# A change to a kernel

A Trainium2 kernel in raw Bass. Each change is traced through the code before it is run; then its result is given, and at the end why.

## The inputs

From the reference program:

~~~python
D_MODEL = 1024
BATCH = 1
SEQ = 256
DEPTH = 1
CONV_A_WIDTH = 512
CONV_A_K = 3
DN_HEADS = 8
DN_DK = 128
DN_DV = 128
DN_CONV_K = 5
CHUNK = 64
DN_QK = DN_HEADS * DN_DK
DN_VW = DN_HEADS * DN_DV
N_BRANCH = 2
D_FF = 2816
N_MOD = 9
EPS = 1e-6
SPLIT_SIZES = (
    CONV_A_WIDTH,
    CONV_A_WIDTH,
    CONV_A_WIDTH,
    2 * DN_QK + DN_VW,
    DN_VW,
    4 * DN_HEADS,
    N_BRANCH * D_MODEL,
)
IN_COLS = sum(SPLIT_SIZES)
SPLIT_OFFSETS = tuple(int(v) for v in np.cumsum(SPLIT_SIZES)[:-1])
DEPTH_2 = 2
N_META = 16
RMS_EPS = 1e-6
D_FF_2 = 4 * D_MODEL
N_EVEN = (DEPTH_2 + 1) // 2
N_ODD = DEPTH_2 // 2
RWKV_HEAD = 64
RWKV_WIDTH = D_MODEL // 2
RWKV_HEADS = RWKV_WIDTH // RWKV_HEAD
DECAY_RANK = 64
ICLR_RANK = 64
GATE_RANK = 128
GN_EPS = RWKV_HEAD * 1e-5
POOL_WIDTH = D_MODEL - RWKV_WIDTH
POOL_WINDOWS = (2, 4, 8, 16)
POOL_GROUPS = len(POOL_WINDOWS)
POOL_GROUP_W = POOL_WIDTH // POOL_GROUPS
EVEN_IN = SHIFT_WIDTH + POOL_WIDTH
DIFF_HEADS = 8
SUBLN_EPS = 1e-5
def setup_inputs(seed=0):
    out = dict(first_inputs(seed))
    for name, value in second_inputs(seed + 1).items():
        if name != "x":
            out[name + "_2"] = value
    return out
def setup_inputs(seed=0):
    import zlib
    import numpy as np
    out = dict(_drawn_inputs(seed))
    spreads = {}
    factors = {'norm_ffn1': 4.367,
     'dn_norm': 35.334,
     'norm_ffn2': 29.41,
     'ev_w_up_2': 2.985,
     'ev_a0_2': 3.246,
     'ev_k_k_2': 102.653,
     'ev_ln_b_2': 3.651,
     'norm_mix': 3.01}
    for name, (base, spread) in spreads.items():
        noise = np.random.default_rng([zlib.crc32(name.encode()), seed]).standard_normal(out[name].shape)
        drawn = base * np.exp(spread * noise) if base else spread * noise
        out[name] = __import__('jax').numpy.asarray(drawn.astype(out[name].dtype))
    for name, factor in factors.items():
        out[name] = (out[name] * factor).astype(out[name].dtype)
    return out
~~~

## The kernel

This version passes the check below. Parts that the changes do not touch are left out, as marked.

~~~python
from contextlib import ExitStack
import numpy as np
import concourse.bass as bass
from concourse import mybir
F32 = mybir.dt.float32
F32R = mybir.dt.float32r
ALU = mybir.AluOpType
ACT = mybir.ActivationFunctionType
AX = mybir.AxisListType
P = 128
D = 1024
DT = D // P
T1 = 256
META = 16
T2 = T1 + META
# ... lines 16 to 19 left out
HEADS = 8
SLAB_K = 8
SLAB_N = 256
RING = 4
# ... lines 24 to 27 left out
LEVELS = 6
# ... lines 29 to 32 left out
RW = 4
# ... lines 34 to 60 left out
    def add(self, sec, between=()):
        sec.r0, sec.s0, sec.o0 = len(self.raw), self.s, self.o
        sec.t0 = self.taken[sec.taker]
# ... lines 64 to 89 left out
        half = w.shape[2] // 2
# ... lines 91 to 100 left out
def by_tiles(name, order):
    def pick(arrays, n, g):
        return tiles_of(arrays[name][0])[:, :, order[n] * SLAB_N:(order[n] + 1) * SLAB_N]
    return pick
# ... lines 105 to 111 stand in the diff
ADA_SLABS, UPFRONT, BESIDE_UP, BESIDE_CA = 36, 8, FF1T, 2
ADA_IN_MIX = (UPFRONT + BESIDE_UP) // 2
ADA_LATE = UPFRONT + BESIDE_UP + BESIDE_CA
# ... lines 115 to 123 left out
    S = {}
    def add(name, pairs, pick, kts=K8, between=(), **kw):
        S[name] = plan.add(Section(name, pairs, kts, pick, **kw), between)
# ... lines 127 to 159 left out
    for r, (sec, n, g) in enumerate(plan.raw):
# ... lines 161 to 164 left out
    half = P // 2
# ... lines 166 to 184 left out
def constants():
# ... lines 186 to 198 left out
    place, cols, at0 = {}, [], 0
# ... lines 200 to 214 left out
def build(nc, t, plan, S, const_cols, place):
    with ExitStack() as ctx:
# ... lines 217 to 226 left out
                def _(sp):
                    nums = sorted(s.num for s in stage_sems)
                    first = nums[0]
                    for a, b in zip(nums, nums[1:] + [None]):
                        if b != a + 1:
                            sp.sem_clear(range(first, a + 1))
                            first = b
# ... lines 234 to 238 left out
        w_hi = sb("w_hi", [P, 2, SLAB_K, SLAB_N], F32R)
        w_lo = sb("w_lo", [P, 2, SLAB_K, SLAB_N], F32R)
# ... lines 241 to 259 left out
        banks = [ctx.enter_context(nc.psum_tensor(f"bank{i}", [P, 512], F32)) for i in range(8)]
        def const(name, rows=P):
            a, b = place[name]
            return cst[0:rows, a:b]
# ... lines 264 to 274 left out
        raw_used = sem("raw_used")
        hi_done = sem("hi_done")
        slab_done = sem("slab_done")
# ... lines 278 to 328 left out
        def following(sec, i, U, u, g, last):
            if g + 1 < sec.g:
                return sec, g + 1, numbers(sec, i, U, u, g + 1)
            if not last:
                return sec, 0, numbers(sec, i, U, u + 1, 0)
            k = order.index(sec) + 1
            return (order[k], 0, numbers(order[k], None, 0, 0, 0)) if k < len(order) else None
        def split_hi(act, nxt):
# ... lines 337 to 339 left out
            kt = sec.kts[g]
# ... lines 341 to 343 left out
        def split_lo(dve, nxt):
            if nxt is None:
                return
            sec, g, (r, r_at, s, s_at, landed) = nxt
            kt = sec.kts[g]
            dve.wait_ge(hi_done, s + 1)
            nc.vector.tensor_tensor(w_lo[:, s_at % 2, 0:kt], raw[:, r_at % RING, 0:kt],
                                    w_hi[:, s_at % 2, 0:kt].bitcast(F32), ALU.subtract).then_inc(raw_used, 1)
# ... lines 352 to 358 left out
        def act_pairs(act, sec, take, peeled=1, ahead=False, whole=True):
# ... lines 360 to 371 left out
        def dve_pairs(dve, sec, take, between=None, ahead=False, whole=True):
# ... lines 373 to 384 left out
        def out_bank(sec, u, j):
            return banks[2 * ((sec.o0 + u) % 2) + j]
# ... lines 387 to 393 stand in the diff
                pe.wait_ge(took[sec.taker], at(i, U, sec.t0 + u + 1))
                if sec.other is not None and (i is None or u < 2):
                    pe.wait_ge(took["act" if sec.taker == "dve" else "dve"], sec.other + min(u + 1, 2))
# ... lines 397 to 402 stand in the diff
                    if lead and lead(u, g):
                        n = lead(u, g)
                        nc.tensor.matmul(banks[5][:, 0:n], w_hi[:, s_at % 2, 0, 0:P], xh[:, 0, 0:n], start=True, stop=True)
                    done = begun if i is None and u == 0 and g == 0 else ()
                    rest = [k for k in range(kt) if k not in done]
# ... lines 408 to 419 left out
                    mm.then_inc(slab_done, 1)
# ... lines 421 to 434 left out
        def dve_ada(dve, blk, b, half, r, r_at, landed, k0=0, k1=KA, odd=stat_odd):
# ... lines 436 to 441 left out
            for k in range(k0, k1):
                src, w = ada_raw[:, r_at % RING, k], c_act[:, KA * half + k:KA * half + k + 1]
                part = odd if k % 2 else even
# ... lines 445 to 483 left out
        class Norm:
# ... lines 485 to 508 left out
            def fold(self, dve, u, sq):
# ... lines 510 to 514 left out
                pair = sq[:, 2 * u - 2:2 * u]
# ... lines 516 to 648 left out
        def joined(x, l, side):
            return x.rearrange("p h (n two b) -> p h n two b", two=2, b=1 << l)[:, :, :, side]
# ... lines 651 to 655 left out
        class Inverse:
# ... lines 657 to 691 left out
            def part(self, x, l, c, side):
# ... lines 693 to 717 left out
            def zero(self, eng, on, l):
                a0 = self.at0
# ... lines 720 to 753 left out
            def begin(self, dve):
                a0, rows = self.at0, slice(0, self.C)
                eye = const("eyes")[rows, 0:self.W][:, None, :].broadcast_to([self.C, self.nh, self.W])
                if a0["yu"]:
                    dve.wait_ge(self.on.yu_ready, a0["yu"])
                    dve.wait_ge(self.on.whole_diag, a0["diag"])
                if not self.first:
                    for c in range(2):
                        nc.vector.tensor_copy(self.x[rows, c, :, 0:self.W], eye)
                        nc.vector.tensor_copy(self.y[rows, c, :, 0:self.W], eye).then_inc(self.on.y_done, 1)
                    return
                half = self.W // 2
                masks = const("levels").rearrange("p (l f n) -> p l f n", l=LEVELS, f=2)
                for c in range(2):
                    y = self.y[rows, c, :, 0:self.W]
                    for r in self.quads:
                        mask = masks[r, 0, self.target, 0:half][:, None, :, None].broadcast_to([self.W, self.nh, half, 1])
                        ins = nc.vector.tensor_tensor(joined(self.y[r, c, :, 0:self.W], 0, self.target), joined(self.a_t[r, c, 0:self.nh, r], 0, self.target), mask, ALU.mult)
                    ins.then_inc(self.on.y_half, 1)
                    nc.vector.tensor_copy(joined(y, 0, self.source), joined(eye, 0, self.source))
                    dve.wait_ge(self.on.y_half, a0["half"] + c + 1)
                    nc.vector.tensor_tensor(joined(y, 0, self.target), joined(eye, 0, self.target), joined(y, 0, self.target), ALU.subtract).then_inc(self.on.y_mid, 1)
# ... lines 776 to 781 stand in the diff
                mask = masks[rows, l, self.flip, 0:half].rearrange("p (n b) -> p n b", b=b)[:, None].broadcast_to([self.C, self.nh, half // b, b])
                for c in range(2):
                    dve.wait_ge(self.on.p_ready, a0["p"] + self.nth(l, c))
                    dve.wait_ge(self.on.p_zero, a0["zero"] + self.nth(l, c))
                    nc.vector.tensor_tensor(joined(self.prod[rows, c, :, 0:self.W], l, self.source), self.by_head(self.p_banks[c], 0, b), mask, ALU.mult).then_inc(self.on.p_done, 1)
            def grow(self, dve, l):
                a0, rows, b = self.at0, slice(0, self.C), 1 << l
                for c in range(2):
                    x, y = self.x[rows, c, :, 0:self.W], self.y[rows, c, :, 0:self.W]
                    part = joined(x, l, self.source)
                    dve.wait_ge(self.on.yu_ready, a0["yu"] + self.nth(l, c))
# ... lines 793 to 797 left out
                    part = joined(y, l, self.target)
                    ins = nc.vector.tensor_tensor(part, part, self.by_head(self.y_banks[c], 0, b), ALU.subtract)
                    if self.turned(l):
                        ins.then_inc(self.on.y_mid, 1)
                        dve.wait_ge(self.on.y_mid, a0["mid"] + 2 * l + c + 1)
                        ins = nc.vector.transpose(x, y)
                    ins.then_inc(self.on.y_done, 1)
# ... lines 805 to 870 left out
        def swiglu(ups, down, gate, norm, then, first=False):
# ... lines 872 to 876 left out
            with ExitStack() as c:
# ... lines 878 to 881 left out
                mid = sb(f"mid{q}", [P, DT, L], c=c)
# ... lines 883 to 886 left out
                with nc.Block() as block:
                    @block.sync
                    def _(sp):
                        if first:
                            opening_sp(sp)
                        load_to(sp, down.r0 + 12 + RING)
                    @block.scalar
                    def _(act):
                        def take(up, n0, i, u, U):
                            n, b = at(i, U, n0 + u), (up.o0 + u) % 2
                            outputs_ready(act, up, i, u, U)
                            nc.scalar.activation(act_out[:, b], out_bank(up, u, 0)[:, 0:L], ACT.Silu).then_inc(gated, 1)
                            taken(act, up, i, u, U)
                            nc.scalar.activation(hid_hi[:, bass.ds(n, 1)], hid[:, b:b + 1], ACT.Copy).then_inc(hid_h, 1)
                        if first:
                            opening_act(act)
                        norm.on_act(act, mid, lambda: split_hi_ahead(act, ups[0]), between_at=5 if first else 0)
                        for up, n0 in zip(ups, first_pair):
                            act_pairs(act, up, lambda i, u, U: take(up, n0, i, u, U), ahead=n0 == 0, whole=up is not ups[-1])
                        split_hi_ahead(act, down)
                        take(ups[-1], first_pair[-1], None, ups[-1].pairs - 1, 0)
                        root_tables(act)
                        def square(i, u, U):
                            taken(act, down, None, u, 0)
                            then.square(act, u, sq)
                        act_pairs(act, down, square, ahead=True)
                    @block.gpsimd
                    def _(pool):
                        def body(i, u, last):
                            n, b = at(i, 2, u), (ups[0].o0 + u) % 2
                            pool.wait_ge(hid_h, n + 1)
                            nc.gpsimd.tensor_tensor(hid_lo[:, bass.ds(n, 1)], hid[:, b:b + 1],
                                                    hid_hi[:, bass.ds(n, 1)].bitcast(F32), ALU.subtract).then_inc(hid_l, 1)
                        each_pair(pool, FF1T, 2, body)
# ... lines 921 to 955 left out
                    def _(pe):
                        def after(i, u, U):
                            blk = (ups[0].ada0 + u) // 2
                            if u % 2:
                                pe_ada(pe, at(i, 2 * U, ups[0].r0 + 2 * u + 1), at(i, U // 2, blk), blk % 2)
                        if first:
                            opening_pe(pe)
                        for up in ups:
                            pe_pairs(pe, up, x1_hi, x1_lo, L, after if up.ada0 else None, norm if up is ups[0] else None, U=4 if up.ada0 else up.pairs,
                                     lead=lambda u, g: (0 if u % 2 or u == 0 else 64) if up.ada0 else (64 if u == 0 else 0), busy=0 if up is not ups[0] else 10 if first else UP_BUSY, busy_bank=5)
                        pe_pairs(pe, down, hid_hi, hid_lo, L, lambda i, u, U: then.total(pe, u - 1, sq) if u else None,
                                 tile_ready=lambda k: pe.wait_ge(hid_l, k + 3))
                        then.total(pe, 3, sq)
# ... lines 969 to 989 left out
        def heads4(bank):
            return bank[:].rearrange("p (h n) -> p h n", h=4)
# ... lines 992 to 1040 left out
        with nc.Block() as block:
            @block.sync
            def _(sp):
                sp.dma_start(w_ba[:], t["w_ba"]).then_inc(small, 16)
                sp.dma_start(heads_row[:], t["heads"]).then_inc(small, 16)
                load_to(sp, S["qkv"].r0 + 12 + RING)
            @block.scalar
            def _(act):
# ... lines 1049 to 1090 left out
                def rows_out(n):
                    act.wait_ge(rows_ready, n + 1)
                    act.wait_ge(end_exp if n in KEYS else kr_done, 1)
                    rows = banks[4 + n % 2][:].rearrange("p (c h n) -> p c h n", c=2, h=2)
# ... lines 1095 to 1286 left out
        a_t = [sb(f"a_t{d}", [P, 2, HEADS, P], c=gdn) for d in range(2)]
# ... lines 1288 to 1300 left out
        STEP_BANKS = {0: ((6, 7),) * 6, 1: ((6, 7), (2, 3), (6, 7), (4, 5), (2, 3), (6, 7))}
# ... lines 1302 to 1304 left out
        with nc.Block() as block:
            @block.sync
            def _(sp):
                load_to(sp, S["gates1"].r0 + 1 + RING)
            @block.tensor
            def _(pe):
                def key_gram(q, bank):
                    c, hh = quarter(q)
                    for k in range(4):
                        kt = kv_t[:, hh + k, c * P:(c + 1) * P]
# ... lines 1315 to 1363 left out
                def step_of(d, n):
                    pair = [banks[b] for b in STEP_BANKS[d][n]]
# ... lines 1366 to 1436 left out
            def _(pool):
                pool.wait_ge(a_done, 4)
                inverse[0].clear(pool)
                inverse[0].on_pool(pool)
                pool.wait_ge(a_done, 8)
                inverse[1].clear(pool)
                inverse[1].on_pool(pool)
# ... lines 1444 to 1609 left out
        yb_hi = sb("yb_hi", [P, HEADS, T1], F32R, fin)
        yb_lo = sb("yb_lo", [P, HEADS, T1], F32R, fin)
# ... lines 1612 to 1615 left out
        z_in, gate_in, z_act, gate_act, yb_done, yb_h, yb_l, m_done, m_h, m_l, tb_done = (
# ... lines 1617 to 1621 left out
        with nc.Block() as block:
            @block.sync
            def _(sp):
                sp.wait_ge(spilled, 16 * 8)
                sp.dma_start(four(zt[:]), stored_tiles(0)).then_inc(z_in, 16)
                sp.dma_start(four(gate[:, 0:DT]), stored_tiles(4)).then_inc(gate_in, 16)
                load_to(sp, S["w_out"].r0 + 4 + RING)
            @block.scalar
            def _(act):
# ... lines 1631 to 1658 left out
                def behind_a(i, u, U):
                    if u == 3:
                        split_hi_ahead(act, S["b_out"])
                    if u in (1, 2):
                        half = u - 1
                        act.wait_ge(yb_done, half + 1)
                        nc.scalar.activation(yb_hi[:, 4 * half:4 * half + 4], o_sum[:, 4 * half:4 * half + 4], ACT.Copy).then_inc(yb_h, 1)
# ... lines 1666 to 1678 left out
            def _(pe):
                def head_sums(i, n, U):
                    pe.wait_ge(on_sq, n + 1)
                    if n >= 2:
                        pe.wait_ge(on_ms, n - 1)
                    out = banks[4 + n % 2][:].rearrange("p (a b) -> p a b", a=2)
                    nc.tensor.matmul(out, const("ones"), osq[:, 2 * (n % 2):2 * (n % 2) + 2], start=True, stop=False)
# ... lines 1686 to 1692 stand in the diff
                norm_ffn2.total(pe, 3, sq_f)
            @block.vector
            def _(dve):
# ... lines 1696 to 1706 left out
                def gated_a(u):
                    outputs_ready(dve, S["a_out"], None, u, 0)
                    dve.wait_ge(gate_act, 1)
                    for j in range(2):
                        k = 2 * u + j
                        ins = nc.vector.tensor_tensor(gate[:, k], gate[:, k], out_bank(S["a_out"], u, j)[:, 0:T1], ALU.mult)
                    ins.then_inc(dve_took, 1)
# ... lines 1714 to 1724 left out
                def low_b(half):
                    hs = slice(4 * half, 4 * half + 4)
                    dve.wait_ge(yb_h, half + 1)
                    nc.vector.tensor_tensor(yb_lo[:, hs], o_sum[:, hs], yb_hi[:, hs].bitcast(F32), ALU.subtract).then_inc(yb_l, 1)
# ... lines 1729 to 1738 stand in the diff
                    outputs_ready(dve, S["b_out"], i, u, U)
                    dve.wait_ge(gate_act, 2)
                    for j in range(2):
                        k = 2 * u + j
                        ins = nc.vector.tensor_tensor(tmp_b[:, u % 2, j], gate[:, DT + k], out_bank(S["b_out"], u, j)[:, 0:T1], ALU.mult)
# ... lines 1744 to 1747 left out
                    nc.vector.tensor_tensor(x1_lo[:, 2 * u:2 * u + 2], merged[:, 2 * u:2 * u + 2], x1_hi[:, 2 * u:2 * u + 2].bitcast(F32), ALU.subtract).then_inc(m_l, 1)
# ... lines 1749 to 1840 left out
        r_t, k_t, v_t = ys[:, 0:4], ys[:, 4:8], ys[:, 8:12]
# ... lines 1842 to 1856 left out
        log_w, log_g, reset, e1, e2, e3, bonus = (sb(n, [P, RW, T2], c=pre) for n in ("log_w", "log_g", "reset", "e1", "e2", "e3", "bonus"))
# ... lines 1858 to 1861 left out
        with nc.Block() as block:
            @block.sync
            def _(sp):
                sp.dma_start(w_up[:], t["ev_ups"][:, 0]).then_inc(q["ev_small"], 16)
                sp.dma_start(g_up[:], t["ev_ups"][:, 1]).then_inc(q["ev_small"], 16)
                load_to(sp, S["ev_u"].r0 + 2 + RING)
            @block.scalar
            def _(act):
# ... lines 1870 to 1905 left out
                def take_u(i, n, U):
                    copy(S["ev_u"], n, SHIFTED + 2 * n)
                    if n == 0:
                        for c in range(3):
                            act.wait_ge(q["vr_mm"], c + 1)
                            C = min(P, T2 - c * P)
# ... lines 1912 to 1917 left out
            def _(dve):
# ... lines 1919 to 1928 left out
                def beside(i, n, U):
# ... lines 1930 to 1943 left out
                    if n == 5:
                        nc.vector.tensor_copy(g_fin[:, :, 0:4], log_g[:, :, 63:T2:64])
                        nc.vector.tensor_copy(g_fin[:, :, 4:5], log_g[:, :, T2 - 1:T2])
                        nc.vector.tensor_tensor(log_w[:], log_g[:], log_w[:], ALU.subtract).then_inc(q["ex"], 1)
# ... lines 1948 to 1953 left out
                    if n == 6:
# ... lines 1955 to 1961 left out
                        ins.then_inc(q["bon"], 1)
# ... lines 1963 to 1968 left out
                link(dve, "dve", nc.vector.tensor_tensor(kk_t[:], kk_t[:], e3[:], ALU.mult))
                link(dve, "dve", nc.vector.scalar_tensor_tensor(out=nb_t[:], in0=kk_t[:], scalar=-1.0, in1=nb_t[:], op0=ALU.mult, op1=ALU.mult))
# ... lines 1971 to 1983 stand in the diff
                    for k in range(RW):
                        ks, out = slice(k * P, (k + 1) * P), banks[4 + k][:, 0:T2]
# ... lines 1986 to 1996 left out
                        if n == 5:
                            pe.wait_ge(q["g_out"], k + 1)
                            pe.wait_ge(q["kk_sq"], 1)
                            nc.tensor.matmul(out, const("halves"), e1[:, k], start=True, stop=True).then_inc(q["kk_sum"], 1)
                def beside_u(i, n, U):
                    if n == 0:
                        pe.wait_ge(q["kk_ms"], 1)
                        pe.wait_ge(q["sh_done"], VAL2 + 1)
                        for c in range(3):
                            C = min(P, T2 - c * P)
# ... lines 2007 to 2017 left out
                pe.wait_ge(act_took, 2 + S["ev_u"].t0 + 1)
# ... lines 2019 to 2021 left out
        rb_at, ak_t, rb_t, rk_t = (sb(n, [P, 2, 2 * RW, P], c=ch) for n in ("rb_at", "ak_t", "rb_t", "rk_t"))
# ... lines 2023 to 2038 left out
        diff, sum_a, sum_b = over_x[:, 0, 0:4], over_x[:, 1, 0:4], over_x[:, 1, 4:8]
        dev = over_hi[:, 0:2 * 512].rearrange("p (c n) -> p c n", c=2)
# ... lines 2041 to 2053 stand in the diff
        POOL_BANKS, POOL_TILES = (6, 7, 2, 3), range(4, 8)
        BEGUN = [(j, k) for j in range(2) for k in POOL_TILES]
        end_cols, end4 = slice(2 * P, T2), lambda x: x.rearrange("p (k n) -> p k n", k=RW)
# ... lines 2057 to 2060 left out
        with nc.Block() as block:
            @block.sync
            def _(sp):
                sp.dma_start(pool_wc[:], t["pool_w"]).then_inc(m["pw"], 16)
            @block.tensor
            def _(pe):
                def gram(x, c, pair):
                    left, right = grams[x]
                    cols, (_, c1) = chunk_cols(c), halves_of(c)
                    for par in range(2):
                        ps = slice(64 * par, 64 * par + 64)
                        for k in range(RW):
                            nc.tensor.matmul(banks[pair[par]][:, k * P:(k + 1) * P], left[ps, k, cols], right[ps, k, cols], start=True, stop=True)
                    for par in range(2):
                        ps = slice(64 * par, 64 * par + 64)
                        for k in range(RW):
                            mm = nc.tensor.matmul(banks[pair[par]][0:64, k * P + 64:(k + 1) * P], hats[c][ps, x % 2, k], right[ps, k, c1], start=True, stop=True)
                        mm.then_inc(m["gr"], 1)
# ... lines 2079 to 2094 left out
                def begin_out(tiles):
                    sec = S["ev_out"]
                    r, _, _, s_at, _ = numbers(sec, None, 0, 0, 0)
# ... lines 2098 to 2107 left out
                def end_sums(n, x):
                    nc.tensor.matmul(banks[7][:, 64 * n:64 * (n + 1)], const("halves"), x, start=True, stop=True).then_inc(m["e_sum"], 1)
                def step_of(c):
                    C, cols = min(P, T2 - c * P), chunk_cols(c)
                    has_state, makes_state = c > 0, c < 2
# ... lines 2113 to 2117 left out
                    if has_state:
                        pe.wait_ge(m["st_out"], c)
                        pe.wait_ge(m["hat2"], 2)
                    for k in range(RW):
                        if has_state:
                            nc.tensor.matmul(banks[0][0:C, k * P:(k + 1) * P], kk_t[:, k, cols], state_bd[:, k], start=True, stop=False, skip_group_check=True)
                        for par in range(2):
                            mm = nc.tensor.matmul(of(banks[0], k, par), head(ak, k, par), of(v_rw[:, c], k, par), start=not has_state, stop=True, skip_group_check=True)
                    mm.then_inc(m["rr"], 1)
                    if makes_state:
# ... lines 2128 to 2134 stand in the diff
                    pe.wait_ge(m["rr_out"], c + 1)
                    for k in range(RW):
                        for par in range(2):
                            mm = nc.tensor.matmul(of(banks[1], k, par), head(inv_c, k, par), of(rhs_r, k, par), start=True, stop=True)
                    mm.then_inc(m["ww"], 1)
# ... lines 2140 to 2143 left out
                    pe.wait_ge(m["ww_out"], c + 1)
                    if makes_state:
                        pe.wait_ge(m["kb_out"], 2 * c + 2)
# ... lines 2147 to 2149 left out
                            mm = nc.tensor.matmul(banks[4][:, ks], rows_kb[c][:, 1, ks], v_rw[:, c, ks], start=False, stop=True)
                        mm.then_inc(m["st"], 1)
                        small.products_y(pe, 2 * c)
# ... lines 2153 to 2160 stand in the diff
                            nc.tensor.matmul(banks[5][:, ks], state_bd[:, k], r_t[:, k, cols], start=True, stop=False, skip_group_check=True)
                            for par in range(2):
                                out = banks[5][64 * par:64 * par + 64, ks]
                                nc.tensor.matmul(out, of(w_r, k, par), head(rb, k, par), start=False, stop=False, skip_group_check=True)
                                mm = nc.tensor.matmul(out, of(v_rw[:, c], k, par), head(rk, k, par), start=False, stop=True, skip_group_check=True)
# ... lines 2166 to 2173 stand in the diff
                    mm.then_inc(m["oo"], 1)
                    if makes_state:
                        small.products_y(pe, 2 * c + 1)
                def idle_slab(bank, times):
                    s = S["ev_out"].s0 % 2
                    keep_busy(w_hi[:, s, 0, 0:P], w_hi[:, s, 1], times, bank)
                cols2 = chunk_cols(2)
                for x, (left, right) in enumerate(grams):
                    for par in range(2):
                        ps = slice(64 * par, 64 * par + 64)
                        for k in range(RW):
# ... lines 2185 to 2207 stand in the diff
                        big.products_y(pe, l)
                big.cross_p(pe)
                rows_of_keys(1)
                big.cross_y(pe)
                pe.wait_ge(m["pw"], 16)
                pe.wait_ge(m["pl"], 1)
                pe.wait_ge(m["gr_out"], 12)
                pool_products(0)
                pe.wait_ge(m["kb_out"], 4)
                pool_products(2)
                big.wait_whole(pe)
# ... lines 2219 to 2223 left out
                pe.wait_ge(m["oo_out"], 3)
# ... lines 2225 to 2230 left out
            def _(pool):
                nc.gpsimd.memset(state_bd[:], 0.0).then_inc(m["bd0"], 1)
                big.zero(pool, nc.gpsimd, 1)
                pool.wait_ge(m["gr_act"], 4)
                pool.wait_ge(big.on.p_zero, 2)
                big.clear(pool)
                for l in range(2, LEVELS):
                    big.zero(pool, nc.gpsimd, l)
            @block.scalar
            def _(act):
                def square(c):
                    C = min(P, T2 - c * P)
# ... lines 2243 to 2246 left out
                def root(c):
                    C = min(P, T2 - c * P)
# ... lines 2249 to 2254 left out
                def outputs(c):
                    C = min(P, T2 - c * P)
# ... lines 2257 to 2284 left out
                act.wait_ge(m["oo"], 3)
                nc.scalar.activation(end_o, banks[5][:, 0:64], ACT.Copy).then_inc(m["oo_out"], 1)
# ... lines 2287 to 2291 left out
                high(1)
            @block.vector
# ... lines 2294 to 2303 stand in the diff
                    f_a, f_b = (g_fin[:, :, 2 * c + x:2 * c + x + 1] for x in range(2))
                    fa, fb = f_a.broadcast_to([P, RW, 64]), f_b.broadcast_to([P, RW, 64])
                    if c:
                        for x in (kk_t[:], r_t):
# ... lines 2308 to 2312 left out
                    ins.then_inc(m["hat2"], 1)
                def windows(part):
# ... lines 2315 to 2352 left out
                def solved(c):
                    C = min(P, T2 - c * P)
                    dve.wait_ge(m["ww"], c + 1)
                    nc.vector.tensor_copy(w_r[0:C], banks[1][0:C]).then_inc(m["ww_out"], 1)
                def right_side(c):
                    C = min(P, T2 - c * P)
                    dve.wait_ge(m["rr"], c + 1)
                    nc.vector.tensor_copy(rhs_r[0:C], banks[0][0:C]).then_inc(m["rr_out"], 1)
                def centred(c):
                    C = min(P, T2 - c * P)
                    dve.wait_ge(m["oo_out"], c + 1)
# ... lines 2364 to 2366 left out
                    nc.vector.tensor_tensor(heads8(dev[0:C, c]), heads8(o_rows[0:C, c]), mean, ALU.subtract).then_inc(m["d2"], 1)
                def variance(c):
                    C = min(P, T2 - c * P)
# ... lines 2370 to 2372 left out
                def normed(c):
                    C = min(P, T2 - c * P)
                    inverse_root(dve, m["y"], c + 1, gn[0:C, 2, c], gn[0:C, 3, c], gn[0:C, 4, c], gn[0:C, 5, c])
                    rstd = gn[0:C, 5, c][:, :, None].broadcast_to([C, HEADS, 64])
                    nc.vector.tensor_tensor(heads8(dev[0:C, c]), heads8(dev[0:C, c]), rstd, ALU.mult).then_inc(m["nrm"], 1)
                for n, x in enumerate((nb_t[:], k_t)):
# ... lines 2379 to 2384 stand in the diff
                    tails = [banks[par][0:TAIL, x * RW * TAIL:(x + 1) * RW * TAIL].rearrange("p (k n) -> p k n", k=RW) for x in range(4)]
# ... lines 2386 to 2394 stand in the diff
                    later(l)
                    if l == 5:
# ... lines 2397 to 2407 stand in the diff
                ins.then_inc(m["g_w"], 1)
                def small_p(l):
                    small.zero(dve, nc.vector, l)
                    small.masked(dve, l)
                for c in range(2):
# ... lines 2413 to 2421 left out
                    else:
                        dve.wait_ge(m["z_hi"], 1)
                        nc.vector.tensor_tensor(x_lo[:, 4:8], z_pool, x_hi[:, 4:8].bitcast(F32), ALU.subtract).then_inc(m["z_lo"], 1)
# ... lines 2425 to 2442 left out
                at0 = scaled(0)
# ... lines 2444 to 2464 left out
        def plain(sec, xh, xl, dst, before=None, norm=None, then=None, L=T2, store=None, begun=()):
            late_then = isinstance(then, LateNorm)
            with ExitStack() as c, nc.Block() as block:
                uid[0] += 1
                tile = lambda name, n=L: sb(f"{name}{uid[0]}", [P, DT, n], c=c)
                mid = tile("mid", before.L if before else L) if before or norm else None
                sq = tile("sq") if norm else None
                @block.sync
                def _(sp):
                    load_to(sp, sec.r0 + sec.pairs * sec.g + RING)
                    if store:
                        store(sp, norm)
# ... lines 2477 to 2500 left out
                def _(dve):
                    if before:
                        before.on_dve(dve, mid)
                    dve_pairs(dve, sec, lambda i, u, U: norm.fold(dve, u, sq) if norm else None)
                    if norm:
                        norm.on_dve(dve, mid)
                @block.tensor
                def _(pe):
                    pe_pairs(pe, sec, xh, xl, L, (lambda i, u, U: norm.total(pe, u - 1, sq) if u else None) if norm else None, before, busy=FIRST_BUSY if before else 0, begun=begun)
                    if norm:
                        norm.total(pe, 3, sq)
                    if then:
                        keep_busy(xh[:, 0, 0:P], xh[:, 1, 0:T1], GAP_BUSY + (LATE_BUSY if late_then else 0))
                    if then and not late_then:
                        for u in range(4):
                            then.total(pe, u, sq)
        def mixer_out(sec, layer, tag, hs, L, xh=x_hi, xl=x_lo, begun=()):
            with ExitStack() as c:
                out = sb(f"mixed{tag}", [P, DT, L], c=c)
                norm, then = Norm(out, L, g_row(layer, 1), add_to=hs, folded=True), LateNorm(hs, L, g_row(layer, 2))
                plain(sec, xh, xl, out, norm=norm, then=then, L=L, begun=begun)
            return then
        def mlp(up, down, layer, before, make_then, hs, L, store=None):
# ... lines 2524 to 2526 left out
            rr = sb(f"late_rr{layer}", [P, L], c=whole)
            norm = Norm(out, L, g_row(layer, 3), add_to=hs, folded=True)
            then = make_then()
            with ExitStack() as c:
# ... lines 2531 to 2535 left out
                mid = over_x[:, 1, :, 0:L]
# ... lines 2537 to 2539 left out
                    def _(sp):
                        load_to(sp, down.r0 + down.pairs * down.g + RING)
                        if store:
                            store(sp, norm)
# ... lines 2544 to 2600 left out
                    def _(pe):
                        def one_total(i, u, U):
                            if i is None and u == 14:
                                before.one_total(pe, squares)
                        pe_pairs(pe, up, *x_of(L), L, one_total, norm=before)
                        pe_pairs(pe, down, hid_hi, hid_lo, L, tile_ready=lambda k: pe.wait_ge(s_lo, 2 + k // 2 + 1))
                        norm.total(pe, 3, squares)
                        if then:
                            keep_busy(hid_hi[:, 0, 0:P], hid_hi[:, 1, 0:T1], GAP_BUSY)
                            for u in range(4):
                                then.total(pe, u, squares)
# ... lines 2612 to 2663 left out
        def target(g, kind, j):
# ... lines 2665 to 2674 left out
            def _(sp):
                sp.dma_start(turning[:], t["turning"]).then_inc(a["turn"], 16)
                sp.dma_start(lam_row[:], t["od_lambda_2"]).then_inc(a["lam"], 16)
                load_to(sp, S["od_out"].r0 + 1 + RING)
# ... lines 2679 to 2878 left out
                    nc.vector.scalar_tensor_tensor(out=both(o_at, g), in0=both(o_at, g), scalar=sub_w[:], in1=art[:, 5], op0=ALU.mult, op1=ALU.mult).then_inc(b_["mid"], 1)
# ... lines 2880 to 3010 left out
    plan, S = make_plan()
    vec = np.zeros((P, len(VECTORS), P), np.float32)
    for v, group in enumerate(VECTORS):
        rows = np.concatenate([given[name].reshape(-1, P) for name, _ in group])
# ... lines 3015 to 3034 left out
~~~

## The check

Each version is built for the chip and then run in the instruction-level simulator with its race detector on. The run must end, and the outputs must be finite and agree with the reference within bounds. A version can fail by a data race, a semaphore race, a deadlock, NaN or inf, wrong values, a read of memory that it has not written, or a refusal by the build. The simulator fills memory that was never written with NaN and refuses most reads of bytes that still belong to an earlier tile.

## Change 1, to the kernel above

~~~diff
--- before.py
+++ after.py
@@ -105,7 +105,7 @@
 EV_ORDER = (6, 2, 3, 0, 1, 4, 5)
 NEEDED = P
 GAP_BUSY, LATE_BUSY, FIRST_BUSY, TAIL_BUSY = 40, 32, 20, 8
-TURN_BUSY, FIRST_TURN_BUSY, HATS_BUSY, STEP_BUSY, END_BUSY, OUT_BUSY, MIX_BUSY = 3, 12, 28, 8, 24, 14, 26
+TURN_BUSY, FIRST_TURN_BUSY, HATS_BUSY, SOLVE_BUSY, STEP_BUSY, END_BUSY, OUT_BUSY, MIX_BUSY = 3, 12, 4, 3, 8, 24, 14, 26
 UP_BUSY, RECURRENT_BUSY = 28, 50
 X_BEFORE = 112
 OPEN_BUSY = (2, 5, 9, 7, 3)
@@ -387,7 +387,7 @@
         def keep_busy(stationary, moving, times, bank=7):
             for _ in range(times):
                 nc.tensor.matmul(banks[bank][:, 0:moving.shape[-1]], stationary, moving, start=True, stop=True)
-        def pe_pairs(pe, sec, xh, xl, L, after=None, norm=None, tile_ready=None, U=2, busy=0, begun=(), by_tiles=False, busy_bank=7, lead=None):
+        def pe_pairs(pe, sec, xh, xl, L, after=None, norm=None, tile_ready=None, U=2, busy=0, begun=(), by_tiles=False, busy_bank=7, lead=None, phases=None):
             if norm:
                 tile_ready = lambda k: norm.wait_tile(pe, k)
             def body(i, u, last):
@@ -397,6 +397,19 @@
                 k0 = 0
                 for g, kt in enumerate(sec.kts):
                     r, r_at, s, s_at, _ = numbers(sec, i, U, u, g)
+                    if phases and i is None and u == 0:
+                        pe.wait_ge(hi_done, s + 1)
+                        for phase, (part, x) in enumerate(((w_hi, xh), (w_hi, xl), (w_lo, xh))):
+                            if phase == 2:
+                                pe.wait_ge(raw_used, r + 1 + RING)
+                            for k in range(kt):
+                                if phase < 2:
+                                    phases[phase](k)
+                                for j in range(2):
+                                    mm = nc.tensor.matmul(out_bank(sec, u, j)[:, 0:L], part[:, s_at % 2, k, j * P:(j + 1) * P], x[:, k, 0:L],
+                                                          start=phase == 0 and k == 0, stop=phase == 2 and k == kt - 1)
+                        mm.then_inc(slab_done, 1)
+                        continue
                     pe.wait_ge(raw_used, r + 1 + RING)
                     if busy and i is None and u == 0 and g == 0:
                         keep_busy(w_hi[:, s_at % 2, 0, 0:P], w_hi[:, s_at % 2, 1], busy, busy_bank)
@@ -776,6 +789,20 @@
                 for c in range(2):
                     dve.wait_ge(self.on.y_mid, a0["mid"] + c + 1)
                     nc.vector.transpose(self.x[rows, c, :, 0:self.W], self.y[rows, c, :, 0:self.W]).then_inc(self.on.y_done, 1)
+            def begin_chunk(self, dve, c):
+                a0, rows, half = self.at0, slice(0, self.C), self.W // 2
+                eye = const("eyes")[rows, 0:self.W][:, None, :].broadcast_to([self.C, self.nh, self.W])
+                masks = const("levels").rearrange("p (l f n) -> p l f n", l=LEVELS, f=2)
+                y = self.y[rows, c, :, 0:self.W]
+                for r in self.quads:
+                    mask = masks[r, 0, self.target, 0:half][:, None, :, None].broadcast_to([self.W, self.nh, half, 1])
+                    ins = nc.vector.tensor_tensor(joined(self.y[r, c, :, 0:self.W], 0, self.target), joined(self.a_t[r, c, 0:self.nh, r], 0, self.target), mask, ALU.mult)
+                ins.then_inc(self.on.y_half, 1)
+                nc.vector.tensor_copy(joined(y, 0, self.source), joined(eye, 0, self.source))
+                dve.wait_ge(self.on.y_half, a0["half"] + c + 1)
+                nc.vector.tensor_tensor(joined(y, 0, self.target), joined(eye, 0, self.target), joined(y, 0, self.target), ALU.subtract).then_inc(self.on.y_mid, 1)
+                dve.wait_ge(self.on.y_mid, a0["mid"] + c + 1)
+                nc.vector.transpose(self.x[rows, c, :, 0:self.W], y).then_inc(self.on.y_done, 1)
             def masked(self, dve, l):
                 half, a0, rows, b = self.W // 2, self.at0, slice(0, self.C), 1 << l
                 masks = const("levels").rearrange("p (l f n) -> p l f n", l=LEVELS, f=2)
@@ -1686,7 +1713,8 @@
                     nc.tensor.matmul(out, const("ones"), qsq[:, 2 * (n % 2):2 * (n % 2) + 2], start=False, stop=True).then_inc(on_sum, 1)
                 pe_pairs(pe, S["gates1"], x1_hi, x1_lo, T1, head_sums)
                 pe_pairs(pe, S["a_out"], ya_hi, ya_lo, T1)
-                pe_pairs(pe, S["b_out"], yb_hi, yb_lo, T1, tile_ready=lambda k: pe.wait_ge(yb_l, k // 4 + 1), by_tiles=True)
+                pe_pairs(pe, S["b_out"], yb_hi, yb_lo, T1, tile_ready=lambda k: None,
+                         phases=(lambda k: pe.wait_ge(yb_h, k // 4 + 1), lambda k: pe.wait_ge(yb_l, k // 4 + 1)))
                 pe_pairs(pe, S["w_out"], x1_hi, x1_lo, T1, lambda i, u, U: norm_ffn2.total(pe, u - 1, sq_f) if u else None,
                          tile_ready=lambda k: pe.wait_ge(m_l, k // 2 + 1), by_tiles=True)
                 keep_busy(x1_hi[:, 0, 0:P], x1_hi[:, 1], OUT_BUSY)
@@ -1729,10 +1757,10 @@
                 a_slab_lo(3)
                 gated_a(1)
                 times_z(1)
+                gated_a(2)
                 low_b(0)
+                low_b(1)
                 split_lo(dve, (S["b_out"], 0, numbers(S["b_out"], None, 0, 0, 0)))
-                low_b(1)
-                gated_a(2)
                 gated_a(3)
                 split_lo_ahead(dve, S["b_out"])
                 def gated_b(i, u, U):
@@ -1971,13 +1999,13 @@
                 dve.wait_ge(q["ex_done"], 3)
                 nc.vector.tensor_tensor(kk_t[:], kk_t[:], log_w[:], ALU.mult)
                 nc.vector.tensor_tensor(nb_t[:], nb_t[:], reset[:], ALU.mult)
-                dve.wait_ge(q["bon"], 1)
-                nc.vector.tensor_tensor(k_t, k_t, reset[:], ALU.mult)
-                nc.vector.tensor_tensor(r_t, r_t, log_g[:], ALU.mult)
-                dve.wait_ge(q["vr_mm"], 3)
-                for k in range(RW):
-                    dve.wait_ge(q["bon_mm"], k + 1)
-                    nc.vector.tensor_tensor(v_t[:, k], v_t[:, k], banks[4 + k][:, 0:T2], ALU.mult)
+            @block.gpsimd
+            def _(pool):
+                pool.wait_ge(q["bon"], 1)
+                pool.wait_ge(q["ex_done"], 1)
+                nc.gpsimd.tensor_tensor(k_t, k_t, reset[:], ALU.mult)
+                pool.wait_ge(q["ex_done"], 2)
+                nc.gpsimd.tensor_tensor(r_t, r_t, log_g[:], ALU.mult)
             @block.tensor
             def _(pe):
                 def beside(i, n, U):
@@ -2041,13 +2069,14 @@
         end_o, end_dev, end_sq, end_ms, end_y, end_tmp, end_root, end_out = (over_hi[:, 2 * 512 + 64 * n:2 * 512 + 64 * (n + 1)] for n in range(8))
         dev2 = over_hi[:, 3 * 512:4 * 512]
         z_pool = over_lo[:, 0:4 * T2].rearrange("p (k n) -> p k n", k=4)
-        names = ("hat", "gr", "gr2", "gr2_out", "gr_act", "gr_out", "hat2", "kb_mm", "kb_out", "rr", "rr_out", "ww", "ww_out", "oo", "oo_out", "st", "st_out", "bd0",
+        names = ("hat", "bonus", "gr", "gr2", "gr2_out", "gr_act", "gr_out", "hat2", "kb_mm", "kb_out", "rr", "rr_out", "ww", "ww_out", "oo", "oo_out", "st", "st_out", "bd0",
                  "pw", "d2", "d2_sq", "ms", "y", "nrm", "tr", "o_done", "pl", "pl_mm", "z_done", "z_hi", "z_lo", "o_hi", "v_b", "g_w",
                  "e_sum", "e_sq", "e_ms", "e_y", "e_done", "e_hi")
         m = {n: sem("c_" + n) for n in names}
         heads8 = lambda x: x.rearrange("p (h n) -> p h n", h=HEADS)
         grams = [(nb_t, kk_t), (k_t, kk_t), (nb_t, r_t), (k_t, r_t)]
         LATER = [(1, 0), (2, 0), (3, 0), (1, 1), (2, 1), (3, 1)]
+        LATER_BANKS = [(2, 3)] + [(6, 7)] * 5
         whole_tail = Chain("tail")
         big = Inverse(rb_at, rinv_x, rinv_y, rprod, rb_at, 2 * RW, P, 0, Chain("rwkv"))
         small = Inverse(rb_at2, rinv_x2, rinv_y2, rprod2, rinv_t2, RW, TAIL, 0, whole_tail, (6, 7), (6, 7))
@@ -2128,7 +2157,7 @@
                         if c == 0:
                             pe.wait_ge(m["z_done"], 2)
                         small.products_p(pe, 2 * c)
-                        idle_slab(1, STEP_BUSY)
+                        idle_slab(1, SOLVE_BUSY)
                     else:
                         begin_out(BEGUN[4:6])
                         small.wait_whole(pe)
@@ -2153,8 +2182,6 @@
                         small.products_p(pe, 2 * c + 1)
                     if c:
                         pe.wait_ge(m["oo_out"], c)
-                    if makes_state:
-                        idle_slab(5, STEP_BUSY)
                     for k in range(RW):
                         if not makes_state:
                             ks = slice(k * TAIL, (k + 1) * TAIL)
@@ -2166,8 +2193,6 @@
                             continue
                         if has_state:
                             nc.tensor.matmul(banks[5][0:C, k * P:(k + 1) * P], r_t[:, k, cols], state_bd[:, k], start=True, stop=False, skip_group_check=True)
-                        if k % 2:
-                            idle_slab(0, 1)
                         for par in range(2):
                             nc.tensor.matmul(of(banks[5], k, par), head(rb, k, par), of(w_r, k, par), start=not has_state, stop=False, skip_group_check=True)
                             mm = nc.tensor.matmul(of(banks[5], k, par), head(rk, k, par), of(v_rw[:, c], k, par), start=False, stop=True, skip_group_check=True)
@@ -2185,23 +2210,22 @@
                             at0 = (x * RW + k) * TAIL
                             mm = nc.tensor.matmul(banks[par][0:TAIL, at0:at0 + TAIL], left[ps, k, cols2], right[ps, k, cols2], start=True, stop=True)
                 mm.then_inc(m["gr2"], 1)
-                for c in range(2):
-                    pe.wait_ge(m["hat"], c + 1)
-                    gram(0, c, ((2, 3), (6, 7))[c])
+                pe.wait_ge(m["hat"], 1)
+                gram(0, 0, (2, 3))
+                pe.wait_ge(m["hat"], 2)
+                pe.wait_ge(m["bonus"], 1)
+                gram(0, 1, (6, 7))
                 for l in range(LEVELS):
                     if l == 0:
                         pe.wait_ge(m["gr2_out"], 2)
-                        pe.wait_ge(m["gr_act"], 4)
-                    if l:
+                        pe.wait_ge(m["gr_act"], 2)
+                        pe.wait_ge(m["hat"], 4)
+                    else:
                         idle_slab(0, TURN_BUSY)
                         big.products_p(pe, l)
-                    if l == 0:
-                        pe.wait_ge(m["hat"], 4)
-                    else:
+                        pe.wait_ge(m["gr_act"], 4)
                         pe.wait_ge(m["gr_out"], 2 * l)
-                    gram(*LATER[l], (6, 7))
-                    if l == 0:
-                        idle_slab(0, 4 * TURN_BUSY)
+                    gram(*LATER[l], LATER_BANKS[l])
                     if l == 5:
                         rows_of_keys(0)
                     if l:
@@ -2294,10 +2318,11 @@
             def _(dve):
                 def later(l):
                     x, c = LATER[l]
+                    pair = LATER_BANKS[l]
                     dst, mask = ((ak_t, "before"), (rb_t, "upto"), (rk_t, "upto"))[x - 1]
                     for par in range(2):
                         dve.wait_ge(m["gr"], 4 + 2 * l + par + 1)
-                        nc.vector.tensor_tensor(dst[:, par, RW * c:RW * c + RW], heads4(banks[6 + par]),
+                        nc.vector.tensor_tensor(dst[:, par, RW * c:RW * c + RW], heads4(banks[pair[par]]),
                                                 const(mask)[:, None, :].broadcast_to([P, RW, P]), ALU.mult).then_inc(m["gr_out"], 1)
                 def rescaled(c):
                     c0, c1 = halves_of(c)
@@ -2379,6 +2404,9 @@
                     for c in range(2):
                         f_a = g_fin[:, :, 2 * c:2 * c + 1].broadcast_to([P, RW, 64])
                         nc.vector.tensor_tensor(hats[c][:, n], x[:, :, halves_of(c)[0]], f_a, ALU.mult).then_inc(m["hat"], 1)
+                for k in range(RW):
+                    ins = nc.vector.tensor_tensor(v_t[:, k], v_t[:, k], banks[4 + k][:, 0:T2], ALU.mult)
+                ins.then_inc(m["bonus"], 1)
                 small.begin(dve)
                 dve.wait_ge(m["gr2"], 1)
                 for par in range(2):
@@ -2386,9 +2414,9 @@
                     for x, (dst, mask) in enumerate(((ak_t2, "before"), (rb_t2, "upto"), (rk_t2, "upto")), 1):
                         nc.vector.tensor_tensor(dst[:, par], tails[x], const(mask)[0:TAIL, 0:TAIL][:, None, :].broadcast_to([TAIL, RW, TAIL]), ALU.mult)
                     nc.vector.tensor_scalar(rb_at2[:, par], tails[0], -1.0, None, ALU.mult).then_inc(m["gr2_out"], 1)
-                split_lo(dve, following(S["ev_u"], None, 2, 1, 0, True))
-                dve.wait_ge(m["gr_act"], 4)
-                big.begin(dve)
+                for c in range(2):
+                    dve.wait_ge(m["gr_act"], c + 3)
+                    big.begin_chunk(dve, c)
                 for l in range(LEVELS):
                     if l:
                         big.masked(dve, l)
@@ -2397,11 +2425,14 @@
                         rescaled(1)
                     if l:
                         big.grow(dve, l)
-                    if l < 4:
+                    if l < 3:
                         windows(l)
+                    if l == 3:
+                        split_lo(dve, following(S["ev_u"], None, 2, 1, 0, True))
                     if l == 4:
                         rescaled(0)
                 big.crossed(dve)
+                windows(3)
                 dve.wait_ge(m["v_b"], 1)
                 for k in range(RW):
                     ins = nc.vector.tensor_scalar(gate_t[:, k], gate_t[:, k], col("ev_ln_w_2", k), None, ALU.mult)
~~~

### Trace

1. Hunks in order.
- Constants: `HATS_BUSY` 28→4, new `SOLVE_BUSY` 3.
- `pe_pairs`: a `phases` branch, on w_hi, w_lo, `hi_done`, `raw_used`, `slab_done`.
- `Inverse.begin_chunk`: one `c` at a time, on x, y, `y_half`, `y_mid`, `y_done`.
- b_out on PE: phases waiting on `yb_h` and `yb_l`. DVE: `gated_a(2)` before `low_b(0)`, and `split_lo` after `low_b(1)`.
- Pre block: the k_t and r_t products go to GpSimd. The v_t product with banks 4 to 7 leaves, with its `vr_mm` and `bon_mm` waits.
- Mix block: semaphore `bonus`, and `LATER_BANKS = [(2, 3)] + [(6, 7)] * 5`. Step idles are cut.
- PE start: `bonus` wait before gram(0,1). Level 0 waits `gr_act` 2, level 1 and up wait `gr_act` 4 after `products_p`.
- DVE: `later` reads `pair`, v_t product after the hats, `begin_chunk` twice, `split_lo` at l=3, `windows(3)` after `crossed`.

2. Phases, pair u=0. `hi_done >= s+1` precedes every w_hi read. For k=0..3 phase 0 waits `yb_h` 1, for k=4..7 it waits 2. Phase 1 does the same with `yb_l`. Phase 2 waits `raw_used >= r+1+RING`, the same value as the old entry wait, before w_lo. `start` is true only at phase 0, k=0, and `stop` only at phase 2, last k. The two j groups sit in different banks, so the bank-wide `first_mm` clearing described in the Trainium skill (PSUM) harms neither. One `slab_done` per slab is kept. Pair 1 has no tile wait, but pair 0 already waited `yb_l` 2. Counts agree.

3. Does the DVE reorder deadlock? `gated_a(2)` waits for a_out pair 2. Its low slab came before (`a_slab_lo(3)` is above), and pairs 0 and 1 are already consumed. `low_b(1)` waits `yb_h` 2, which ACT gives in `behind_a` at u=2, with no need of b_out's low slab. PE stops in phase 1 for `yb_l`, issued before `split_lo` and dependent on PE only for a_out slabs, which PE has already finished. No cycle.

4. GpSimd products. All operands are SBUF, so no PSUM access. `bon` 1 follows the DVE reads of k_t and r_t. The thresholds `ex_done` 1 and 2 assume reset is the first exponential and log_g the second; the ACT lines 1870-1905 are left out. DVE's own wait for 3 before using log_w fits that order. The next readers, the hats and grams, are in the next Block. That is consistent, not proven.

5. v_t product. `bon_mm` wrote banks 4 to 7 in the block before. In the new block PE writes (0,1) for tails and (2,3) for gram(0,0). `pe.wait_ge(m["bonus"], 1)` comes before gram(0,1) in (6,7) and, in PE order, before any use of 4 or 5. The single increment sits on the last of four DVE instructions. `v_b` comes from unprinted code; if ACT touches v_t after its `gr` waits, PE's bonus wait orders it.

6. `begin_chunk`. Index c is the parity, since rb_at is [P, 2, 2*RW, P] and its eight head slots cover both chunks. ACT's four copies come in gram order: (chunk 0, parity 0), (0,1), (1,0), (1,1). Parity 0 is complete at `gr_act` 3 and parity 1 at 4, which is `c + 3`. `y_half` waits 1 then 2, `y_mid` 1 then 2, `y_done` reaches 1 then 2. Same-engine reads are covered by those waits. Good.

7. Level 0 gram. `gram(*LATER[0], (2, 3))` needs ACT to have drained gram(0,0): `gr_act` 2. It reads the k hats: `hat` 4. So this write is ordered after the earlier readers.

8. Who frees (2,3) afterwards? DVE's `later(0)` reads banks 2 and 3, then raises `gr_out` to 2. DVE reaches it only after both `begin_chunk` calls. PE at l=1 runs `idle_slab(0, TURN_BUSY)`, then `big.products_p(pe, 1)`, and only then `gr_act` 4 and `gr_out` 2. At level 1 the product needs x from `begin_chunk`, that is `y_done`, which DVE signals before `later(0)`.

9. Does `products_p` use 2 and 3? `big` takes the default banks, whose definition is not printed. A product writes one bank per c (8 heads x 32 columns). Bank 0 is idled in, and 6 and 7 hold later grams, so p and y plausibly share 2 to 5. `pool_products(2)` uses POOL_BANKS entries 2 and 3, banks 2 and 3, and PE issues it after `big.cross_y(pe)` and a `kb_out` wait and before `big.wait_whole(pe)`. With y in (2,3) it could overwrite the cross result before it is read in the passing kernel. With p in (2,3) it is safe, because the y product follows DVE's read of p. This points to p in (2,3) and y in (4,5), unless `pool_products` holds an unseen wait.

10. With p in (2,3), PE's parity-0 product can start after `y_done` 1, while DVE is still in `begin_chunk(1)`, and writes bank 2 before `later(0)` has read gram(1,0). In the old kernel that gram lived in (6,7), guarded by `gr_out`, so the product met no unread data. The three idle matmuls are time, not order.

11. Remaining places. `LATER[1]` in (6,7) has `gr_act` 4. `split_lo` at l=3 still precedes the ev_out steps. `windows(3)` after `crossed` delays `v_b`, which DVE itself waits for next, so there is no cycle. Removed idles carried no wait.

12. Weighing: everything with printed counts closes. The open point is the move of gram(1,0) to banks 2 and 3, whose reader is not waited for before `products_p(1)`. The inferred bank layout makes that an unordered PE write against a DVE read. If the p banks are (4,5) instead, `gr_out` 2 before `products_y(1)` closes it and the version should pass. The forecast leans to a data race, with real uncertainty from the unprinted defaults.

Verdict before the run: it fails with a data race (chance of passing: 47 in 100).

### Result

The version passed the check.

## Why change 1 passed

A near version read memory that it had not written, or went out of bounds:

~~~text
RuntimeError: Attempt to read data for sbuf tensor rb_at (id: 109) accessed memory that's potentially conflicting with
  - mid_e (line 218, 
~~~

From that version to this one:

~~~diff
--- before.py
+++ after.py
@@ -2416,5 +2416,5 @@
                     nc.vector.tensor_scalar(rb_at2[:, par], tails[0], -1.0, None, ALU.mult).then_inc(m["gr2_out"], 1)
                 for c in range(2):
-                    dve.wait_ge(m["gr_act"], 2 * c + 2)
+                    dve.wait_ge(m["gr_act"], c + 3)
                     big.begin_chunk(dve, c)
                 for l in range(LEVELS):
~~~

The easiest place to break is the early start of the large inverse. `big` is built on `rb_at`, shaped `[P, 2, 2 * RW, P]`, with `2 * RW` = 8 heads, and `begin_chunk(dve, c)` reads `self.a_t[r, c, 0:self.nh, r]`. Its `c` is therefore the parity axis, and one call reads all eight head slots: four from chunk 0 and four from chunk 1. `gram` finishes parity 0 then parity 1 of a chunk, and chunk 0 comes first. If the four `gr_act` copies follow that order (likely; ACT's lines are not printed), parity 0 is whole only at count 3 and parity 1 at 4.

The line that holds is `dve.wait_ge(m["gr_act"], c + 3)`. The near version waited for `2 * c + 2`, which is 2 for c = 0 and 4 for c = 1. At 2 only chunk 0 is covered, so slots 4 to 7 of parity 0 may be unwritten. The message fits: a read of `rb_at` met bytes still belonging to the earlier tile `mid_e`. It names no instruction, so the first call as the reader is likely. The second call has the same threshold in both versions. The deciding rule, that a read must be ordered after its last writer, comes from the code's slices. The refusal comes from the message.

On a chip. No chip run of this version is shown, and a pass in the simulator leaves that open.

The trace in hindsight. Step 9 went wrong, and steps 10 and 12 built on it. It placed p in banks 2 and 3 because `pool_products(2)` follows `big.cross_y(pe)`, and never asked what that call's own guard, `pe.wait_ge(m["kb_out"], 4)`, protects. The first pair of `POOL_BANKS = (6, 7, 2, 3)` is preceded by the wait for `gr_out` 12, which frees 6 and 7. By the same pattern, `kb_out` 4 likely frees 2 and 3 from `rows_of_keys`. `rows_of_keys(0)` is issued after `big.products_p(pe, l)` at l = 5 and `rows_of_keys(1)` after `big.cross_p(pe)`, so p in 2 and 3 would sit under those writes. On that reading no product meets gram(1,0), and `pe.wait_ge(m["gr_out"], 2 * l)` at l = 1 orders its drain before the later users of the pair. The passing run reported no race there. Step 6 counted `c + 3` correctly. It should have been ranked as the riskiest access.

To carry over. When a whole-array wait is split into per-part waits, list which increments fill each part along the axis the reader slices. A part indexed by parity is complete only after the last chunk's copy for that parity.
